# A change to a kernel

A Trainium2 kernel in raw Bass for eight cores. Each change is traced through the code before it is run; then its result is given, and at the end why.

## The inputs

From the reference program:

~~~python
D_MODEL = 1024
BATCH = 16
SEQ = 4096
DEPTH = 1
POOL_GROUPS = 4
POOL_WINDOWS = (2, 4, 8, 16)
POOL_WIDTH = D_MODEL // 2
POOL_GROUP_DIM = POOL_WIDTH // POOL_GROUPS
N_HEADS = 8
QK_NOPE_DIM = 128
QK_ROPE_DIM = 64
V_DIM = 128
Q_LORA = D_MODEL // 4
KV_LORA = D_MODEL // 8
QK_DIM = QK_NOPE_DIM + QK_ROPE_DIM
ROPE_THETA = 10000.0
Q_BLOCK = 128
D_FF = 4 * D_MODEL
EPS = 1e-6
IN_COLS = POOL_WIDTH + Q_LORA + KV_LORA + QK_ROPE_DIM + 2 * D_MODEL
SPLITS = tuple(np.cumsum([POOL_WIDTH, Q_LORA, KV_LORA, QK_ROPE_DIM, D_MODEL]).tolist())
def setup_inputs(seed: int = 0) -> dict:
    key = jax.random.key(seed)
    ks = jax.random.split(key, 24)
    L, D = DEPTH, D_MODEL
    def w(k, shape, fan_in):
        return jax.random.normal(k, shape, jnp.float32) * fan_in ** -0.5
    def gain(k, shape):
        return 1.0 + 0.01 * jax.random.normal(k, shape, jnp.float32)
    x = jax.random.normal(ks[0], (BATCH, SEQ, D), jnp.float32)
    offsets = jax.random.randint(ks[1], (BATCH, 1), 0, 1024, jnp.int32)
    positions = (jnp.arange(SEQ, dtype=jnp.int32)[None, :] + offsets).astype(jnp.int32)
    return {
        "x": x,
        "positions": positions,
        "g_mix": gain(ks[2], (L, D)),
        "w_in": w(ks[3], (L, D, IN_COLS), D),
        "b_gate": 0.01 * jax.random.normal(ks[4], (L, 2 * D), jnp.float32),
        "pool_w": w(ks[5], (L, POOL_GROUPS, POOL_GROUP_DIM, POOL_GROUP_DIM), POOL_GROUP_DIM),
        "pool_scale": gain(ks[6], (L, POOL_WIDTH)),
        "w_pool_proj": w(ks[7], (L, POOL_WIDTH, D), POOL_WIDTH),
        "g_q": gain(ks[8], (L, Q_LORA)),
        "w_uq": w(ks[9], (L, Q_LORA, N_HEADS * QK_DIM), Q_LORA),
        "g_kv": gain(ks[10], (L, KV_LORA)),
        "w_ukv": w(ks[11], (L, KV_LORA, N_HEADS * (QK_NOPE_DIM + V_DIM)), KV_LORA),
        "w_attn_proj": w(ks[12], (L, N_HEADS * V_DIM, D), N_HEADS * V_DIM),
        "w_out": w(ks[13], (L, D, D), D),
        "g_mlp": gain(ks[14], (L, D)),
        "w_mlp_in": w(ks[15], (L, D, D_FF), D),
        "w_mlp_out": w(ks[16], (L, D_FF, D), D_FF),
        "g_final": gain(ks[17], (D,)),
    }
~~~

## The kernel

This version passes the check below. Parts that the changes do not touch are left out, as marked.

~~~python
import math
import numpy as np
import concourse.bass as bass
import concourse.mybir as mybir
from concourse.bass_utils import run_bass_kernel_spmd
F32 = mybir.dt.float32
BF16 = mybir.dt.bfloat16
I32 = mybir.dt.int32
U8 = mybir.dt.uint8
ALU = mybir.AluOpType
AF = mybir.ActivationFunctionType
D = 1024
T = 512
NH = 8
NP = NH // 2
EPS = 1e-6
SCALE = 1.0 / math.sqrt(192.0)
NSLOT = 5
N_CORES = 8
C_GMIX, C_GMLP, C_GFIN, C_PSC, C_GQ, C_GKV, C_BG, C_INVF, C_SGN, C_EPS, NCOL = 0, 8, 16, 24, 28, 30, 31, 47, 48, 49, 50
HOST_PIECES = ([("z", i) for i in range(5)] + [("g", i) for i in range(8)] + [("wqr", 0)]
               + [("wo", i) for i in range(4)] + [("w1", i) for i in range(16)] + [("w2", i) for i in range(16)])
MADE_PIECES = [("wqa", 0)] + [("wpp", i) for i in range(2)] + [("wvo", i) for i in range(4)]
WSC = {p: i for i, p in enumerate(HOST_PIECES + MADE_PIECES)}
ZSETS = [[4, 5], [6, 7], [8], [0, 1], [2, 3]]
ZORDER = [4, 5, 6, 7, 8, 0, 1, 2, 3]
def lhs_piece(W, colsets):
    K = W.shape[0]
    kc = K // 128
    out = np.zeros((128, 2048), np.float32)
    blocks = [W[:, cs].reshape(kc, 128, 128).transpose(1, 0, 2) for cs in colsets]
    arr = np.stack(blocks, axis=1).reshape(128, -1)
    out[:, : arr.shape[1]] = arr
    return out
def host_prep(inp):
# ... lines 36 to 97 left out
    invcnt = np.tile((1.0 / np.arange(1, 17, dtype=np.float32))[None, :], (128, 1)).astype(np.float32)
    return dict(wst=wst, A1=A1, A2=A2, A3=A3, A4=A4, poolwt=poolwt, wpp=wpp, cols=cols, ident=ident, tri=tri,
                invcnt=invcnt)
def build(nseq=2, nch=8):
    S_LEN = nch * T
    NTOK = nseq * S_LEN
    NCHUNK = nseq * nch
    nc = bass.Bass("TRN2", target_bir_lowering=False)
    x_d = nc.dram_tensor("x", [NCHUNK, 128, 8 * T], F32, kind="ExternalInput").ap()
    pos_d = nc.dram_tensor("pos", [1, NTOK], I32, kind="ExternalInput").ap()
    wst_d = nc.dram_tensor("wst", [len(HOST_PIECES), 128, 2048], F32, kind="ExternalInput").ap()
    A1_d = nc.dram_tensor("A1", [128, 2048], F32, kind="ExternalInput").ap()
    A2_d = nc.dram_tensor("A2", [128, 1024], F32, kind="ExternalInput").ap()
    A3_d = nc.dram_tensor("A3", [128, 1024], F32, kind="ExternalInput").ap()
    A4_d = nc.dram_tensor("A4", [128, 8192], F32, kind="ExternalInput").ap()
    poolwt_d = nc.dram_tensor("poolwt", [128, 512], F32, kind="ExternalInput").ap()
    wpp_d = nc.dram_tensor("wpp", [128, 4096], F32, kind="ExternalInput").ap()
    cols_d = nc.dram_tensor("cols", [128, NCOL], F32, kind="ExternalInput").ap()
    ident_d = nc.dram_tensor("ident", [128, 128], F32, kind="ExternalInput").ap()
    tri_d = nc.dram_tensor("tri", [128, 128], F32, kind="ExternalInput").ap()
    invcnt_d = nc.dram_tensor("invcnt", [128, 16], F32, kind="ExternalInput").ap()
    out_d = nc.dram_tensor("out", [NCHUNK, 128, 8 * T], F32, kind="ExternalOutput").ap()
    wsc_d = nc.dram_tensor("wsc", [len(WSC), 128, 2048], BF16).ap()
    ctxs = []
    def sb(name, shape, dt):
        cm = nc.sbuf_tensor(name, shape, dt)
        ctxs.append(cm)
        return cm.__enter__()
    def ps(name, shape, dt):
        cm = nc.psum_tensor(name, shape, dt)
        ctxs.append(cm)
        return cm.__enter__()
    def sem(name):
        cm = nc.semaphore("s_" + name)
        ctxs.append(cm)
        return cm.__enter__()
    ring = sb("ring", [128, NSLOT * 2048], BF16)
    X = [sb("X%d" % i, [128, 8, T], F32) for i in range(2)]
# ... lines 136 to 164 left out
    banks = [psS[:, i, :] for i in range(4)] + [psO[:, i, :] for i in range(2)] + [psJ[:, i, :] for i in range(2)]
    def V(t, off, nbytes, dt):
        return t[:, off:off + nbytes].bitcast(dt)
    fT = V(fTu, 0, 32768, BF16).rearrange("p (g t) -> p g t", g=32)
    uT = V(fTu, 0, 8448, F32).rearrange("p (g t) -> p g t", g=4)
# ... lines 170 to 177 left out
    PT = [V(PTu, 2048 * i, 2048, BF16).rearrange("p (e t) -> p e t", e=2) for i in range(4)]
    NPT = 4
# ... lines 180 to 191 left out
    poolwts = V(rbufu, 4096, 1024, BF16).rearrange("p (g c) -> p g c", g=4)
    A1s = hT2[:, 0:4, :].rearrange("p a (b r) -> p (a b) r", r=256)
    A2s = hT2[:, 4:6, :].rearrange("p a (b c) -> p (a b) c", c=128)
    A3s = hT2[:, 6:8, :].rearrange("p a (b c) -> p (a b) c", c=128)
    wppf = gts[:].rearrange("p a t -> p (a t)").bitcast(F32).rearrange("p (g n) -> p g n", g=4)
    wppb = X[1][:, 0:4, :].rearrange("p a t -> p (a t)").bitcast(BF16).rearrange("p (g n) -> p g n", g=4)
    wpps = X[1][:, 4:8, :].rearrange("p a t -> p (a t)").bitcast(BF16).rearrange("p (q j g m) -> p q j g m", q=2, j=4, g=4)
    zdst = [uT[:, g, 16:528] for g in range(4)] + [cq[:, 0, :], cq[:, 1, :], ckv, kr, krs]
    def col(i):
        return cols[:, i:i + 1]
    class Eng:
        def __init__(self, e):
            self.e, self.met, self.held = e, {}, None
        def wait_ge(self, sem, val):
            if val <= self.met.get(sem.name, 0):
                return
            self.met[sem.name] = val
            if self.held:
                self.e.wait_ge(*self.held)
            self.held = (sem, val)
        def flush(self):
            if self.held:
                self.e.wait_ge(*self.held)
            self.held = None
            return self.e
        def go(self, ins):
            held, self.held = self.held, None
            if held:
                ins._wait_ge(*held)
            return ins
    pe, dve, act, pool, sp = Eng(nc.tensor), Eng(nc.vector), Eng(nc.scalar), Eng(nc.gpsimd), Eng(nc.sync)
    xsem, osem, psem = sem("x"), sem("out"), sem("pos")
    rsem = [sem("ring%d" % s) for s in range(NSLOT)]
    GROUP = {"z": 1, "g": 2, "wqr": 1, "wo": 4, "w1": 4, "w2": 4, "wqa": 1, "wpp": 2, "wvo": 4}
    gsem = {(k, i): sem("w_%s%d" % (k, i)) for k, i in HOST_PIECES + MADE_PIECES if i % GROUP[k] == 0}
    csem = {(k, i): gsem[(k, i - i % GROUP[k])] for k, i in HOST_PIECES + MADE_PIECES}
    s_cols, s_inv, s_ident, s_tri, s_poolw, s_wppf = [sem(n) for n in
        ("cols", "invcnt", "ident", "tri", "poolwt", "wpp_in")]
    s_A1, s_A2, s_A3, s_A4 = sem("A1"), sem("A2"), sem("A3"), [sem("A4_%d" % i) for i in range(4)]
    s_const, s_bgh = sem("const"), sem("bgh")
    s_wqam, s_wqae, s_wvm, s_wvD, s_wvA = [sem(n) for n in ("wqa_mm", "wqa_ev", "wvo_mm", "wvo_evD", "wvo_evA")]
    s_wpsc, s_wpm, s_wpe = sem("wpp_scaled"), sem("wpp_mm"), sem("wpp_ev")
    zmm, zA, zD = sem("z_mm"), sem("z_evA"), sem("z_evD")
    sqs, ssqmm, lnq, rst = sem("lat_sq"), sem("lat_mm"), sem("lat_ln"), sem("lat_rstd")
    gmm, gev = sem("gate_mm"), sem("gate_ev")
    posd, s_posi, phas, phsub, trig = sem("posf"), sem("posi"), sem("phase"), sem("phase_sub"), sem("trig")
    cqns, ckvns, ktr, ckvt = sem("cqn"), sem("ckvn"), sem("ktr_mm"), sem("ckvtok")
    kts, kt2s, krd = sem("kt1"), sem("kt2"), sem("kr")
    qamm, qaA, qaD = sem("qabs_mm"), sem("qabs_evA"), sem("qabs_evD")
    qrmm, rts, qrs = sem("qr_mm"), sem("rt"), sem("qr")
    halos, padd, pst, pxt, hcp, dadd, dxt, dhc = [sem(n) for n in
        ("halo_in", "pool_addP", "pooled", "pool_edgeP", "halo_outP", "pool_addD", "pool_edgeD", "halo_outD")]
    smm, exps, pvmm, esad, finmm, fln, frc, ocA, ocD, ots = [sem(n) for n in
        ("s_mm", "exp", "pv_mm", "esum", "fin_mm", "fin_ln", "fin_rec", "o_evA", "o_evD", "oT")]
    gpl, gvo, gtt, yts = sem("gp_mm"), sem("gv_mm"), sem("gate_mul"), sem("yT")
    womm, woad = sem("wo_mm"), sem("x_add")
    n1sq, n1mm, n1ln, n1rs, n1h = [sem("n1_" + n) for n in ("sq", "mm", "ln", "rstd", "h")]
    n2sq, n2mm, n2ln, n2rs, n2h = [sem("n2_" + n) for n in ("sq", "mm", "ln", "rstd", "h")]
    nfsq, nfmm, nfln, nfrs, nfo = [sem("nf_" + n) for n in ("sq", "mm", "ln", "rstd", "out")]
    m1mm, rel, fsD, fsP = sem("m1_mm"), sem("relu"), sem("fT_D"), sem("fT_P")
    m2mm, m2ad = sem("m2_mm"), sem("x_add2")
    NKB = [4 * (ci % nch) + 4 for ci in range(NCHUNK)]
    NU = [NP * n for n in NKB]
    U0 = [sum(NU[:ci]) for ci in range(NCHUNK + 1)]
    TAIL = (8, 24)
    def mlp_upto(ci, u):
        return (512 - sum(TAIL)) * (u + 1) // NU[ci] if 1 <= ci < NCHUNK else 0
    def mlp1_done(m):
        return min(m, 256) // 8
    def mlp2_done(m):
        return max(m - 256, 0) // 32
    def slot_items(ci):
        out = []
        for u in range(NU[ci]):
            p, kb = divmod(u, NKB[ci])
            out.append(("s", u))
            if p >= 1 and kb == min(2, NKB[ci] - 1):
                out.append(("f", p - 1))
            if u == NU[ci] // 4 and ci + 1 < NCHUNK:
                out.append(("n", 0))
        out.append(("f", NP - 1))
        return out
    ITEMS = [slot_items(ci) for ci in range(NCHUNK)]
    SLOT = [{it: k % 2 for k, it in enumerate(ITEMS[ci])} for ci in range(NCHUNK)]
    P1JOBS = ([("z", n) for n in range(5)] + [("n2", 0)] + [("z", n) for n in range(5, 9)] + [("ss", 0), ("ss", 1)]
              + [("g", n) for n in range(8)] + [("kt", 0)] + [("qa", h) for h in range(8)]
              + [("g", n) for n in range(8, 12)] + [("qr", n) for n in range(8)] + [("g", n) for n in range(12, 16)])
    P1BANK = {j: k % 8 for k, j in enumerate(P1JOBS)}
    PIECES = []
    for ci in range(NCHUNK + 1):
        if ci < NCHUNK:
            PIECES += [(ci, "z", i) for i in range(5)] + [(ci, "g", i) for i in range(4)] + [(ci, "wqa", 0)]
            PIECES += [(ci, "g", 4), (ci, "g", 5), (ci, "wqr", 0), (ci, "g", 6), (ci, "g", 7)]
        if ci >= 1:
            PIECES += [(ci, "w1", i) for i in range(16)] + [(ci, "w2", i) for i in range(16)]
        if ci < NCHUNK:
            PIECES += [(ci, "wpp", 0), (ci, "wvo", 0), (ci, "wvo", 1), (ci, "wpp", 1), (ci, "wvo", 2), (ci, "wvo", 3)]
            PIECES += [(ci, "wo", i) for i in range(4)]
    PAT = {p: g for g, p in enumerate(PIECES)}
    def z_out(n, ci):
        return (zD, 5 * ci + n // 2 + 1) if n % 2 == 0 else (zA, 4 * ci + n // 2 + 1)
    def qabs_out(h, ci):
        return (qaA, 4 * ci + h // 2 + 1) if h % 2 == 0 else (qaD, 4 * ci + h // 2 + 1)
    def ft_out(fc, ci):
        return (fsP, 10 * ci + fc // 3 + 1) if fc % 3 == 2 else (fsD, 22 * ci + fc + 1 - (fc + 1) // 3)
    def piece_free(g):
        ci, kind, i = PIECES[g]
        if kind == "z":
            return zmm, 9 * ci + [2, 4, 5, 7, 9][i]
        if kind == "g":
            return gmm, 16 * ci + 2 * i + 2
        if kind == "wqa":
            return qamm, 8 * ci + 8
        if kind == "wqr":
            return qrmm, 8 * ci + 8
        if kind == "w1":
            return m1mm, 32 * (ci - 1) + 2 * i + 2
        if kind == "w2":
            return m2mm, 16 * (ci - 1) + i + 1
        if kind == "wpp":
            return gpl, 8 * ci + 4 * i + 4
        if kind == "wvo":
            return gvo, 8 * ci + 2 * i + 2
        return womm, 8 * ci + 2 * i + 2
    def load_x_norm(ci):
        if ci >= 3:
            sp.wait_ge(osem, 16 * (ci - 2))
        if ci == 1:
            sp.wait_ge(n1h, 8)
        sp.flush().dma_start(out=X[max(ci - 1, 0) % 2][:].rearrange("p a t -> p (a t)"), in_=x_d[ci]).then_inc(xsem, 16)
    def load_x_residual(ci):
        if ci + 1 < NCHUNK:
            sp.wait_ge(n1h, 8 * (ci + 2))
        else:
            sp.wait_ge(osem, 16 * (ci - 1))
        sp.flush().dma_start(out=X[ci % 2][:].rearrange("p a t -> p (a t)"), in_=x_d[ci]).then_inc(xsem, 16)
    def x_norm_in(ci):
        return xsem, 16 * (2 * ci if ci else 1)
    def x_residual_in(ci):
        return xsem, 16 * (2 * ci + 3 if ci + 1 < NCHUNK else 2 * NCHUNK)
    def load_pos(ci):
        if ci >= 1:
            sp.wait_ge(yts, 8 * ci)
        sp.flush().dma_start(out=posi, in_=pos_d[0:1, ci * T:(ci + 1) * T].partition_broadcast(128)).then_inc(psem, 16)
    def store(ci):
        sp.wait_ge(nfo, 8 * ci + 8)
        sp.flush().dma_start(out=out_d[ci], in_=X[ci % 2][:].rearrange("p a t -> p (a t)")).then_inc(osem, 16)
    def load_piece(g):
        s = g % NSLOT
        if g >= NSLOT:
            sp.wait_ge(*piece_free(g - NSLOT))
        sp.wait_ge(csem[PIECES[g][1:]], 16 * GROUP[PIECES[g][1]])
        sp.flush().dma_start(out=ring[:, s * 2048:(s + 1) * 2048], in_=wsc_d[WSC[PIECES[g][1:]]]).then_inc(rsem[s], 16)
    def sp_program():
        load_x_norm(0)
# ... lines 347 to 361 left out
        for g, (ci, kind, i) in enumerate(PIECES):
            load_piece(g)
            if (kind, i) == ("z", 4) and ci + 1 < NCHUNK:
                load_x_norm(ci + 1)
            if (ci == 0 and (kind, i) == ("wpp", 0)) or (1 <= ci < NCHUNK and (kind, i) == ("w2", 8)):
                load_x_residual(ci)
            if (kind, i) == ("wo", 3):
# ... lines 369 to 375 left out
    def take(b, gives):
        if b in freed_by:
            pe.wait_ge(*freed_by[b])
        freed_by[b] = gives
    def piece(ci, kind, i):
        g = PAT[(ci, kind, i)]
        s = g % NSLOT
        pe.wait_ge(rsem[s], 16 * (g // NSLOT + 1))
        return ring[:, s * 2048:(s + 1) * 2048]
    def chain(b, lhs, rhs, done):
        n = len(lhs)
        for k in range(n):
            ins = pe.go(nc.tensor.matmul(out=banks[b], lhsT=lhs[k], rhs=rhs[k], start=(k == 0), stop=(k == n - 1)))
        ins.then_inc(done, 1)
    def pe_z(ci, n):
        zp = [0, 0, 1, 1, 2, 3, 3, 4, 4][n]
        j = ZSETS[zp].index(ZORDER[n])
        b = P1BANK[("z", n)]
        take(b, z_out(n, ci))
        rv = piece(ci, "z", zp).rearrange("p (j k m) -> p j k m", j=2, k=8)
        pe.wait_ge(n1h, 8 * ci + 8)
        chain(b, [rv[:, j, kc, :] for kc in range(8)], [hT1[:, kc, :] for kc in range(8)], zmm)
    def pe_gate(ci, n):
        b = P1BANK[("g", n)]
        take(b, (gev, 16 * ci + n + 1))
        gv = piece(ci, "g", n // 2).rearrange("p (j k m) -> p j k m", j=2, k=8)
        chain(b, [gv[:, n % 2, kc, :] for kc in range(8)], [hT1[:, kc, :] for kc in range(8)], gmm)
    def pe_n1_sum(ci, b):
        pe.wait_ge(s_const, 1)
        pe.wait_ge(n1sq, 4 * ci + 4)
        chain(b, [onesb[:]] * 8, [sqA[:, kc, :] for kc in range(8)], n1mm)
    def pe_n2_sum(ci):
        b = P1BANK[("n2", 0)]
        take(b, (n2ln, ci + 1))
        pe.wait_ge(n2sq, 4 * ci + 4)
        chain(b, [onesb[:]] * 8, [sqB[:, kc, :] for kc in range(8)], n2mm)
    def pe_nf_sum(ci, b):
        take(b, (nfln, ci + 1))
        pe.wait_ge(nfsq, 4 * ci + 4)
        chain(b, [onesb[:]] * 8, [sqA[:, kc, :] for kc in range(8)], nfmm)
    def pe_latent_sums(ci):
        for i, sl in enumerate(((0, 1), (2,))):
            b = P1BANK[("ss", i)]
            take(b, (lnq, 2 * ci + i + 1))
            pe.wait_ge(sqs, 2 * ci + i + 1)
            chain(b, [onesb[:] for _ in sl], [sq[:, k, :] for k in sl], ssqmm)
    def pe_ktrans(ci):
        c = ci % nch
        b = P1BANK[("kt", 0)]
        take(b, (ckvt, ci + 1))
        pe.wait_ge(ckvns, ci + 1)
        for i in range(4):
            ins = pe.go(nc.tensor.transpose(out=banks[b].bitcast(BF16)[:, i * 128:(i + 1) * 128],
                        in_=ckvnT[:, c * T + i * 128:c * T + (i + 1) * 128], identity=identb[:]))
        ins.then_inc(ktr, 1)
    def pe_qabs(ci):
        wv = piece(ci, "wqa", 0).rearrange("p (k h c) -> p k h c", k=2, h=8)
        pe.wait_ge(cqns, 2 * ci + 2)
        for h in range(NH):
            b = P1BANK[("qa", h)]
            take(b, qabs_out(h, ci))
            chain(b, [wv[:, rc, h, :] for rc in range(2)], [cqnT[:, rc, :] for rc in range(2)], qamm)
    def pe_qr(ci):
        wv = piece(ci, "wqr", 0).rearrange("p (j k m) -> p j k m", j=8, k=2)
        for n in range(8):
            j, i = divmod(n, 2)
            b = P1BANK[("qr", n)]
            take(b, (rts, 8 * ci + n + 1))
            chain(b, [wv[:, 4 * i + j, rc, :] for rc in range(2)], [cqnT[:, rc, :] for rc in range(2)], qrmm)
    def pe_mlp(ci, m):
        if m < 256:
            fc, kc = divmod(m, 8)
            b = 6 + fc % 2
            if kc == 0:
                take(b, (rel, 32 * ci + fc + 1))
                pe.wait_ge(n2h, 8 * ci + 8)
            rv = piece(ci + 1, "w1", fc // 2).rearrange("p (j k m) -> p j k m", j=2, k=8)
            ins = pe.go(nc.tensor.matmul(out=banks[b], lhsT=rv[:, fc % 2, kc, :], rhs=hT2[:, kc, :], start=(kc == 0),
                        stop=(kc == 7)))
            if kc == 7:
                ins.then_inc(m1mm, 1)
        else:
            d, kc = divmod(m - 256, 32)
            b = 6 + d % 2
            if kc == 0:
                take(b, (m2ad, 8 * ci + d + 1))
            if d == 0:
                pe.wait_ge(*ft_out(kc, ci))
            rv = piece(ci + 1, "w2", 2 * d + kc // 16).rearrange("p (k m) -> p k m", k=16)
            ins = pe.go(nc.tensor.matmul(out=banks[b], lhsT=rv[:, kc % 16, :], rhs=fT[:, kc, :], start=(kc == 0),
                        stop=(kc == 31)))
            if kc % 16 == 15:
                ins.then_inc(m2mm, 1)
    def pe_attention(ci):
        c = ci % nch
        nkb = NKB[ci]
        u0 = U0[ci]
        items = iter(ITEMS[ci])
        def scores(u):
            p, kb = divmod(u, nkb)
            off = max(0, kb - 4 * c) * 128
            b = 2 * SLOT[ci][("s", u)]
            for e in range(2):
                take(b + e, (exps, u0 + u + 1))
                pe.wait_ge(*qabs_out(2 * p + e, ci))
            if kb == 0:
                pe.wait_ge(qrs, 4 * ci + p + 1)
            if u == 0:
                pe.wait_ge(krd, ci + 1)
                pe.wait_ge(ckvt, ci + 1)
                pe.wait_ge(s_const, 2)
            for e in range(2):
                pe.go(nc.tensor.matmul(out=banks[b + e][:, off:512], lhsT=ckvnT[:, kb * 128:(kb + 1) * 128],
                      rhs=qabs[:, 2 * p + e, off:512], start=True, stop=False))
                if kb >= 4 * c:
                    pe.go(nc.tensor.matmul(out=banks[b + e][:, off:off + 128], lhsT=identb[:], rhs=maskb[:],
                          start=False, stop=False))
            for e in range(2):
                ins = pe.go(nc.tensor.matmul(out=banks[b + e][:, off:512],
                            lhsT=kr2[64 * e:64 * e + 64, kb * 128:(kb + 1) * 128],
                            rhs=qr[64 * e:64 * e + 64, p, off:512], start=False, stop=True))
            ins.then_inc(smm, 1)
        def row_sums(p):
            b = 2 * SLOT[ci][("f", p)]
            for e in range(2):
                take(b + e, (fln, NP * ci + p + 1))
            pe.wait_ge(s_const, 3)
            pe.wait_ge(esad, u0 + (p + 1) * nkb)
            for e in range(2):
                ins = pe.go(nc.tensor.matmul(out=banks[b + e], lhsT=onesf[:], rhs=esum[p % 2][:, e, :], start=True,
                            stop=True))
            ins.then_inc(finmm, 1)
        def upto(last):
            for kind, i in items:
                if kind == "s":
                    scores(i)
                elif kind == "f":
                    row_sums(i)
                else:
                    b = 2 * SLOT[ci][("n", 0)]
                    take(b, (n1ln, ci + 2))
                    take(b + 1, (n1ln, ci + 2))
                    pe_n1_sum(ci + 1, b)
                if (kind, i) == last:
                    return
        upto(("s", 0))
        for u in range(NU[ci]):
            p, kb = divmod(u, nkb)
            off = max(0, kb - 4 * c) * 128
            if u + 1 < NU[ci]:
                upto(("s", u + 1))
            for m in range(mlp_upto(ci, u - 1) if u else 0, mlp_upto(ci, u)):
                pe_mlp(ci - 1, m)
            if kb == 0:
                take(4, (ocA, NP * ci + p + 1))
                take(5, (ocD, NP * ci + p + 1))
            pe.wait_ge(exps, u0 + u + 1)
            for e in range(2):
                ins = pe.go(nc.tensor.matmul(out=banks[4 + e][:, off:512], lhsT=ckvtok[:, kb, :],
                            rhs=PT[(u0 + u) % NPT][:, e, off:512], start=(kb == 0), stop=(kb == nkb - 1)))
            ins.then_inc(pvmm, 1)
        if ci:
            for m in range(512 - sum(TAIL), 512 - TAIL[1]):
                pe_mlp(ci - 1, m)
        upto(("f", NP - 1))
        if ci:
            for m in range(512 - TAIL[1], 512):
                pe_mlp(ci - 1, m)
    def pe_gate_phase(ci):
        for mc in range(8):
            b0, b1 = 2 * (mc % 4), 2 * (mc % 4) + 1
            wpv = piece(ci, "wpp", mc // 4).rearrange("p (j g m) -> p j g m", j=4, g=4)
            take(b0, (gtt, 16 * ci + 2 * mc + 1))
            chain(b0, [wpv[:, mc % 4, g, :] for g in range(4)], [pooledT[:, g, :] for g in range(4)], gpl)
            wvv = piece(ci, "wvo", mc // 2).rearrange("p (j h m) -> p j h m", j=2, h=8)
            take(b1, (gtt, 16 * ci + 2 * mc + 2))
            pe.wait_ge(ots, NP * ci + NP)
            chain(b1, [wvv[:, mc % 2, h, :] for h in range(8)], [oT[:, h, :] for h in range(8)], gvo)
            if mc == 3 and ci >= 1:
                pe_nf_sum(ci - 1, 0)
    def pe_wout(ci):
        for d in range(8):
            wv = piece(ci, "wo", d // 2).rearrange("p (j k m) -> p j k m", j=2, k=8)
            take(d, (woad, 8 * ci + d + 1))
            for k in range(8):
                pe.wait_ge(yts, 8 * ci + k + 1)
                ins = pe.go(nc.tensor.matmul(out=banks[d], lhsT=wv[:, d % 2, k, :], rhs=yT[:, k, :], start=(k == 0),
                            stop=(k == 7)))
            ins.then_inc(womm, 1)
    def pe_program():
        pe.wait_ge(s_A1, 16)
        pe.wait_ge(s_A2, 16)
        for n in range(4):
            rc, hg = divmod(n, 2)
            take(n, (s_wqae, n + 1))
            for i in range(4):
                ins = pe.go(nc.tensor.matmul(out=banks[n][:, i * 128:(i + 1) * 128],
                            lhsT=A1s[:, hg * 4 + i, rc * 128:(rc + 1) * 128], rhs=A2s[:, hg * 4 + i, :],
                            start=True, stop=True))
            ins.then_inc(s_wqam, 1)
        pe.wait_ge(s_poolw, 16)
        for n in range(8):
            g, nh = divmod(n, 2)
            b = (4 + n) % 8
            take(b, (s_wpe, n + 1))
            pe.wait_ge(s_wpsc, g + 1)
            pe.go(nc.tensor.matmul(out=banks[b], lhsT=poolwts[:, g, :], rhs=wppb[:, g, nh * 512:(nh + 1) * 512],
                  start=True, stop=True)).then_inc(s_wpm, 1)
        pe.wait_ge(s_A3, 16)
        for q in range(4):
            pe.wait_ge(s_A4[q], 16)
        for n in range(16):
            h, nh = divmod(n, 2)
            b = (4 + n) % 8
            take(b, (s_wvD if (h + nh) % 2 == 0 else s_wvA, h + 1))
            pe.go(nc.tensor.matmul(out=banks[b], lhsT=A3s[:, h, :], rhs=A4s[:, h, nh * 512:(nh + 1) * 512],
                  start=True, stop=True)).then_inc(s_wvm, 1)
        take(0, (n1ln, 1))
        pe_n1_sum(0, 0)
        pe.wait_ge(s_ident, 16)
        for ci in range(NCHUNK):
            for n in range(5):
                pe_z(ci, n)
            if ci >= 1:
                pe_n2_sum(ci - 1)
            for n in range(5, 9):
                pe_z(ci, n)
# ... lines 603 to 607 left out
            for n in range(8, 12):
                pe_gate(ci, n)
            pe_qr(ci)
            for n in range(12, 16):
                pe_gate(ci, n)
            pe_attention(ci)
            pe_gate_phase(ci)
            pe_wout(ci)
        pe_n2_sum(NCHUNK - 1)
        for m in range(512):
            pe_mlp(NCHUNK - 1, m)
        pe_nf_sum(NCHUNK - 1, 0)
    def act_z(ci, n):
        zi = ZORDER[n]
        if zi < 4:
            act.wait_ge(halos, ci + 1)
        act.wait_ge(zmm, 9 * ci + n + 1)
        act.go(nc.scalar.activation(out=zdst[zi], in_=banks[P1BANK[("z", n)]], func=AF.Copy)).then_inc(zA, 1)
    def act_gate(ci, n):
        mc, i = divmod(n, 2)
        if ci == 0:
            act.wait_ge(s_bgh, 1)
            act.wait_ge(s_wpsc, 4)
        else:
            act.wait_ge(gtt, 16 * ci)
        act.wait_ge(gmm, 16 * ci + n + 1)
        act.go(nc.scalar.activation(out=gts[:, 8 * i + mc, :], in_=banks[P1BANK[("g", n)]], func=AF.Tanh,
               scale=0.5, bias=bgh[:, 8 * i + mc:8 * i + mc + 1])).then_inc(gev, 1)
    def act_rstd(src, mm, k, ln, rs_):
        act.wait_ge(mm, k + 1)
        act.go(nc.scalar.activation(out=rstdn[:], in_=src, func=AF.Ln, scale=1.0 / D, bias=col(C_EPS))).then_inc(ln, 1)
        act.wait_ge(ln, k + 1)
        act.go(nc.scalar.activation(out=rstdn[:], in_=rstdn[:], func=AF.Exp, scale=-0.5)).then_inc(rs_, 1)
    def act_n2_squares(ci):
        for k in range(4):
            act.wait_ge(woad, 8 * ci + 2 * k + 2)
            act.go(nc.scalar.activation(out=sqB[:, 2 * k:2 * k + 2, :], in_=X[ci % 2][:, 2 * k:2 * k + 2, :],
                   func=AF.Square)).then_inc(n2sq, 1)
    def act_nf_squares(ci):
        for k in range(4):
            act.wait_ge(m2ad, 8 * ci + 2 * k + 2)
            act.go(nc.scalar.activation(out=sqA[:, 2 * k:2 * k + 2, :], in_=X[ci % 2][:, 2 * k:2 * k + 2, :],
                   func=AF.Square)).then_inc(nfsq, 1)
    def act_relu(ci, fc):
        if fc >= 3:
            act.wait_ge(*ft_out(fc - 3, ci))
        act.wait_ge(m1mm, 32 * ci + fc + 1)
        act.go(nc.scalar.activation(out=rbuf[fc % 3], in_=banks[6 + fc % 2], func=AF.Relu)).then_inc(rel, 1)
    def act_attention(ci):
        c = ci % nch
        nkb = NKB[ci]
        u0 = U0[ci]
        items = iter(ITEMS[ci])
        def upto(last):
            for kind, i in items:
                b = 2 * SLOT[ci][(kind, i)]
                if kind == "s":
                    off = max(0, i % nkb - 4 * c) * 128
                    if u0 + i >= NPT:
                        act.wait_ge(pvmm, u0 + i + 1 - NPT)
                        act.wait_ge(esad, u0 + i + 1 - NPT)
                    act.wait_ge(smm, u0 + i + 1)
                    act.go(nc.scalar.activation(out=PT[(u0 + i) % NPT][:, :, off:512], in_=psS[:, b:b + 2, off:512],
                           func=AF.Exp, scale=SCALE)).then_inc(exps, 1)
                elif kind == "f":
                    n = NP * ci + i
                    if n >= 1:
                        act.wait_ge(ots, n)
                    act.wait_ge(finmm, n + 1)
                    act.go(nc.scalar.activation(out=rs, in_=psS[:, b:b + 2, :], func=AF.Ln)).then_inc(fln, 1)
                    act.wait_ge(fln, n + 1)
                    act.go(nc.scalar.activation(out=rs, in_=rs, func=AF.Exp, scale=-1.0)).then_inc(frc, 1)
                else:
                    act_rstd(banks[b], n1mm, ci + 1, n1ln, n1rs)
                if (kind, i) == last:
                    return
        upto(("s", 0))
        for u in range(NU[ci]):
            p, kb = divmod(u, nkb)
            if u + 1 < NU[ci]:
                upto(("s", u + 1))
            for fc in range(mlp1_done(mlp_upto(ci, u - 1) if u else 0), mlp1_done(mlp_upto(ci, u))):
                act_relu(ci - 1, fc)
            if kb == nkb - 1:
                n = NP * ci + p
                if n >= 1:
                    act.wait_ge(ots, n)
                act.wait_ge(pvmm, u0 + u + 1)
                act.go(nc.scalar.activation(out=osb[:, 0, :], in_=banks[4], func=AF.Copy)).then_inc(ocA, 1)
        upto(("f", NP - 1))
    def act_program():
        for n in range(16):
            h, nh = divmod(n, 2)
            if (h + nh) % 2 == 1:
                act.wait_ge(s_wvm, n + 1)
                act.go(nc.scalar.activation(out=stg[:, 2 * nh:2 * nh + 2, :, h, :],
                       in_=banks[(4 + n) % 8].rearrange("p (q j m) -> p q j m", q=2, j=2), func=AF.Copy
                       )).then_inc(s_wvA, 1)
        act.wait_ge(s_cols, 16)
        act_rstd(banks[0], n1mm, 0, n1ln, n1rs)
        act.wait_ge(csem[("wvo", 0)], 64)
        for ci in range(NCHUNK):
            act_z(ci, 1)
            act_z(ci, 3)
            act.wait_ge(zD, 5 * ci + 1)
            act.wait_ge(zA, 4 * ci + 1)
            if ci:
                act.wait_ge(ots, NP * ci)
            act.go(nc.scalar.activation(out=sq[:, 0:2, :], in_=cq[:, :, :], func=AF.Square)).then_inc(sqs, 1)
            act.wait_ge(zD, 5 * ci + 2)
            act.go(nc.scalar.activation(out=sq[:, 2, :], in_=ckv, func=AF.Square)).then_inc(sqs, 1)
            act_z(ci, 5)
            act_z(ci, 7)
            if ci:
                act_rstd(banks[P1BANK[("n2", 0)]], n2mm, ci - 1, n2ln, n2rs)
            for i, n in enumerate((256, 128)):
                act.wait_ge(ssqmm, 2 * ci + i + 1)
                act.go(nc.scalar.activation(out=rstd[:, i, :], in_=banks[P1BANK[("ss", i)]], func=AF.Ln,
                       scale=1.0 / n, bias=col(C_EPS))).then_inc(lnq, 1)
                act.wait_ge(lnq, 2 * ci + i + 1)
                act.go(nc.scalar.activation(out=rstd[:, i, :], in_=rstd[:, i, :], func=AF.Exp, scale=-0.5
                       )).then_inc(rst, 1)
            for n in range(4):
                act_gate(ci, n)
            for i, tv in enumerate((ts_, tc_)):
                act.wait_ge(phsub, 2 * ci + i + 1)
                act.go(nc.scalar.activation(out=tv, in_=tv, func=AF.Sin,
                       scale=(col(C_SGN) if i == 0 else float(2 * np.pi * (1 - 1e-6))))).then_inc(trig, 1)
            for n in range(4, 8):
                act_gate(ci, n)
            for h in range(0, NH, 2):
                act.wait_ge(qamm, NH * ci + h + 1)
                act.go(nc.scalar.activation(out=qabs[:, h, :], in_=banks[P1BANK[("qa", h)]], func=AF.Copy
                       )).then_inc(qaA, 1)
            for n in range(8, 16):
                act_gate(ci, n)
            act.wait_ge(qrs, 4 * ci + 4)
            act.wait_ge(cqns, 2 * ci + 2)
            act.wait_ge(ckvns, ci + 1)
            act.wait_ge(krd, ci + 1)
            act_attention(ci)
            if ci:
                act_nf_squares(ci - 1)
                act_rstd(banks[0], nfmm, ci - 1, nfln, nfrs)
            act.wait_ge(gvo, 8 * ci + 8)
            act_n2_squares(ci)
            if ci:
                act.wait_ge(nfo, 8 * ci)
        act_rstd(banks[P1BANK[("n2", 0)]], n2mm, NCHUNK - 1, n2ln, n2rs)
        for fc in range(32):
            act_relu(NCHUNK - 1, fc)
        act_nf_squares(NCHUNK - 1)
        act_rstd(banks[0], nfmm, NCHUNK - 1, nfln, nfrs)
    def dve_h(dst, ci, xb, k, gcol, done):
        dve.go(nc.vector.scalar_tensor_tensor(out=dst[:, k, :], in0=X[xb][:, k, :], scalar=col(gcol + k),
               in1=rstdn[:], op0=ALU.mult, op1=ALU.mult)).then_inc(done, 1)
    def dve_z(ci, n):
        zi = ZORDER[n]
        if zi < 4:
            dve.wait_ge(halos, ci + 1)
        dve.wait_ge(zmm, 9 * ci + n + 1)
        dve.go(nc.vector.tensor_copy(out=zdst[zi], in_=banks[P1BANK[("z", n)]])).then_inc(zD, 1)
    def pooled_of(ci, g, last):
        dve.go(nc.vector.scalar_tensor_tensor(out=pooledT[:, g, :], in0=last[:, 16:528], scalar=1.0 / 2 ** (g + 1),
               in1=uT[:, g, 16:528], op0=ALU.mult, op1=ALU.subtract)).then_inc(pst, 1)
    def dve_pool_group(ci, g):
        w = 2 ** (g + 1)
        n0 = 3 * ci + (0 if g == 0 else 1)
        src = uT[:, g, :]
        bufs = [sAD, sBD]
        dve.wait_ge(*z_out(5 + g, ci))
        if g == 1:
            dve.wait_ge(pst, 4 * ci + 3)
            if ci % nch == 0:
                dve.wait_ge(dxt, (ci // nch) * 4 + 2)
        for k in range(g + 1):
            sh, lo = 2 ** k, 2 ** (k + 1) - 1
            if k:
                dve.wait_ge(dadd, n0 + k)
            dve.go(nc.vector.tensor_tensor(out=bufs[k % 2][:, lo:528], in0=src[:, lo:528], in1=src[:, lo - sh:528 - sh],
                   op=ALU.add)).then_inc(dadd, 1)
            src = bufs[k % 2]
        dve.wait_ge(dadd, n0 + g + 1)
        pooled_of(ci, g, src)
        if ci % nch == 0:
            other = bufs[(g + 1) % 2]
            n = (ci // nch) * 4 + 2 * g
            if ci == 0:
                dve.wait_ge(s_inv, 16)
            dve.go(nc.vector.tensor_tensor(out=other[:, 0:w - 1], in0=src[:, 16:16 + w - 1], in1=invcnt[:, 0:w - 1],
                   op=ALU.mult)).then_inc(dxt, 1)
            dve.wait_ge(pst, 4 * ci + 3 + g)
            dve.wait_ge(dxt, n + 1)
            dve.go(nc.vector.tensor_tensor(out=pooledT[:, g, 0:w - 1], in0=other[:, 0:w - 1],
                   in1=uT[:, g, 16:16 + w - 1], op=ALU.subtract)).then_inc(dxt, 1)
        dve.go(nc.vector.tensor_copy(out=halo[:, 16 * g:16 * (g + 1)], in_=uT[:, g, 512:528])).then_inc(dhc, 1)
    def dve_qr(ci, j):
        n = 4 * ci + j
        if n >= 1:
            dve.wait_ge(qrs, n)
        for i, (rt, tv) in enumerate(((rt1, tc_), (rt2, ts_))):
            dve.wait_ge(qrmm, 8 * ci + 2 * j + i + 1)
            dve.go(nc.vector.tensor_tensor(out=rt, in0=banks[P1BANK[("qr", 2 * j + i)]], in1=tv, op=ALU.mult
                   )).then_inc(rts, 1)
    def dve_mlp_square(ci, fc):
        if fc % 3 != 2:
            dve.wait_ge(rel, 32 * ci + fc + 1)
            dve.go(nc.vector.tensor_tensor(out=fT[:, fc, :], in0=rbuf[fc % 3], in1=rbuf[fc % 3], op=ALU.mult
                   )).then_inc(fsD, 1)
    def dve_mlp_add(ci, d):
        Xd = X[ci % 2][:, d, :]
        dve.wait_ge(m2mm, 16 * ci + 2 * d + 2)
        dve.go(nc.vector.tensor_tensor(out=Xd, in0=banks[6 + d % 2], in1=Xd, op=ALU.add)).then_inc(m2ad, 1)
    def dve_nf(ci, k):
        dve.wait_ge(nfrs, ci + 1)
        dve.wait_ge(m2ad, 8 * ci + k + 1)
        dve_h(X[ci % 2], ci, ci % 2, k, C_GFIN, nfo)
    def dve_attention(ci):
        c = ci % nch
        nkb = NKB[ci]
        u0 = U0[ci]
        u_n1 = NU[ci] // 4 + 1
        u_fin = min(3, nkb - 1)
        def normalise(p):
            n = NP * ci + p
            dve.wait_ge(ocA, n + 1)
            dve.wait_ge(ocD, n + 1)
            dve.wait_ge(frc, n + 1)
            dve.go(nc.vector.tensor_tensor(out=oT[:, 2 * p:2 * p + 2, :], in0=osb, in1=rs, op=ALU.mult)).then_inc(ots, 1)
        def mlp(m0, m1):
            for fc in range(mlp1_done(m0), mlp1_done(m1)):
                dve_mlp_square(ci - 1, fc)
            for d in range(mlp2_done(m0), mlp2_done(m1)):
                dve_mlp_add(ci - 1, d)
        for u in range(NU[ci]):
            p, kb = divmod(u, nkb)
            off = max(0, kb - 4 * c) * 128
            es, pt = esum[p % 2], PT[(u0 + u) % NPT]
            dve.wait_ge(exps, u0 + u + 1)
            if kb == 0:
                if NP * ci + p >= 2:
                    dve.wait_ge(finmm, NP * ci + p - 1)
                dve.go(nc.vector.tensor_copy(out=es, in_=pt)).then_inc(esad, 1)
            else:
                dve.wait_ge(esad, u0 + u)
                dve.go(nc.vector.tensor_tensor(out=es[:, :, off:512], in0=es[:, :, off:512], in1=pt[:, :, off:512],
                       op=ALU.add)).then_inc(esad, 1)
            if p >= 1 and kb == u_fin:
                normalise(p - 1)
            mlp(mlp_upto(ci, u - 1) if u else 0, mlp_upto(ci, u))
            if kb == nkb - 1:
                n = NP * ci + p
                if n >= 1:
                    dve.wait_ge(ots, n)
                dve.wait_ge(pvmm, u0 + u + 1)
                dve.go(nc.vector.tensor_copy(out=osb[:, 1, :], in_=banks[5])).then_inc(ocD, 1)
            if ci + 1 < NCHUNK and u_n1 <= u < u_n1 + 4:
                dve.wait_ge(n1rs, ci + 2)
                for k in range(2 * (u - u_n1), 2 * (u - u_n1) + 2):
                    dve_h(hT1, ci + 1, ci % 2, k, C_GMIX, n1h)
        normalise(NP - 1)
        if ci:
            mlp(512 - sum(TAIL), 512)
    def dve_program():
        nc.vector.memset(onesb[:], 1.0).then_inc(s_const, 1)
        dve.wait_ge(s_tri, 16)
        dve.go(nc.vector.tensor_scalar(out=maskb[:], in0=trib[:], scalar1=-1.0, scalar2=30000.0, op0=ALU.add,
               op1=ALU.mult)).then_inc(s_const, 1)
        nc.vector.memset(onesf[:], 1.0).then_inc(s_const, 1)
        dve.wait_ge(s_cols, 16)
        dve.go(nc.vector.tensor_scalar(out=bgh[:], in0=cols[:, C_BG:C_BG + 16], scalar1=0.5, scalar2=None,
               op0=ALU.mult)).then_inc(s_bgh, 1)
        dve.wait_ge(s_wppf, 16)
        for g in range(4):
            dve.go(nc.vector.tensor_scalar(out=wppb[:, g, :], in0=wppf[:, g, :], scalar1=col(C_PSC + g), scalar2=None,
                   op0=ALU.mult)).then_inc(s_wpsc, 1)
        for n in range(4):
            rc, hg = divmod(n, 2)
            dve.wait_ge(s_wqam, n + 1)
            dve.go(nc.vector.tensor_copy(out=wqas[:, rc, hg * 4:(hg + 1) * 4, :],
                   in_=banks[n].rearrange("p (h c) -> p h c", h=4))).then_inc(s_wqae, 1)
        for n in range(8):
            g, nh = divmod(n, 2)
            dve.wait_ge(s_wpm, n + 1)
            dve.go(nc.vector.tensor_copy(out=wpps[:, nh, :, g, :],
                   in_=banks[(4 + n) % 8].rearrange("p (j m) -> p j m", j=4))).then_inc(s_wpe, 1)
        for n in range(16):
            h, nh = divmod(n, 2)
            if (h + nh) % 2 == 0:
                dve.wait_ge(s_wvm, n + 1)
                dve.go(nc.vector.tensor_copy(out=stg[:, 2 * nh:2 * nh + 2, :, h, :],
                       in_=banks[(4 + n) % 8].rearrange("p (q j m) -> p q j m", q=2, j=2))).then_inc(s_wvD, 1)
        dve.wait_ge(*x_norm_in(0))
        dve.wait_ge(n1rs, 1)
        for k in range(8):
            dve_h(hT1, 0, 0, k, C_GMIX, n1h)
        dve.wait_ge(csem[("wvo", 0)], 64)
        for ci in range(NCHUNK):
            c = ci % nch
# ... lines 907 to 958 left out
            for mc in range(8):
                for i in range(2):
# ... lines 961 to 964 left out
                    dve.go(nc.vector.scalar_tensor_tensor(out=t12[mc % 2][i], in0=gts[:, 8 * i + mc, :], scalar=1.0,
                           in1=banks[2 * (mc % 4) + i], op0=ALU.add, op1=ALU.mult)).then_inc(gtt, 1)
                if ci and mc >= 4:
                    dve_nf(ci - 1, 2 * (mc - 4))
                    dve_nf(ci - 1, 2 * (mc - 4) + 1)
# ... lines 970 to 1015 left out
    def pool_n1_squares(ci):
        pool.wait_ge(*x_norm_in(ci))
        xb = max(ci - 1, 0) % 2
        if ci >= 3:
            pool.wait_ge(nfmm, ci - 2)
        if ci >= 1:
            pool.wait_ge(n1mm, ci)
        for k in range(4):
            pool.go(nc.gpsimd.tensor_tensor(out=sqA[:, 2 * k:2 * k + 2, :], in0=X[xb][:, 2 * k:2 * k + 2, :],
                    in1=X[xb][:, 2 * k:2 * k + 2, :], op=ALU.mult)).then_inc(n1sq, 1)
    def pool_mlp_square(ci, fc):
        if fc % 3 == 2:
            pool.wait_ge(rel, 32 * ci + fc + 1)
            pool.go(nc.gpsimd.tensor_tensor(out=fT[:, fc, :], in0=rbuf[fc % 3], in1=rbuf[fc % 3], op=ALU.mult
                    )).then_inc(fsP, 1)
# ... lines 1031 to 1045 left out
        for ci in range(NCHUNK):
# ... lines 1047 to 1100 left out
_CACHE = {}
def kernel(**inputs):
    x = np.asarray(inputs["x"], np.float32)
    pos = np.asarray(inputs["positions"], np.int32)
    B, SL, _ = x.shape
# ... lines 1106 to 1124 left out
~~~

## The check

Each version is built for the chip and then run in the instruction-level simulator with its race detector on. The run must end, and the outputs must be finite and agree with the reference within bounds. A version can fail by a data race, a semaphore race, a deadlock, NaN or inf, wrong values, a read of memory that it has not written, or a refusal by the build. The simulator fills memory that was never written with NaN and refuses most reads of bytes that still belong to an earlier tile. The race detector takes semaphore waits and drains, with what follows from them, as order. Queue order serves between TensorE's matmuls and transposes, except in the row-tile case below; on another engine it does not order a compute instruction's write after an earlier compute instruction's read, whatever the distance. It also counts as data races, when nothing orders them, two engines on one PSUM bank and 32-partition quadrant, reads included; two matmuls from different row tiles of one tiling mode into one bank and quadrant; and two Pool instructions in which different Q7 cores both read or both write the same 16 partitions, the cores being counted from each operand's start partition. A wait on an engine's compute instruction covers its earlier compute instructions. Most reads of SBUF or PSUM bytes last written under another tensor's name are refused, padding included.

## Change 1, to the kernel above

~~~diff
--- before.py
+++ after.py
@@ -265,9 +265,9 @@
         for u in range(NU[ci]):
             p, kb = divmod(u, NKB[ci])
             out.append(("s", u))
-            if p >= 1 and kb == min(2, NKB[ci] - 1):
+            if p >= 1 and kb == min(3, NKB[ci] - 3):
                 out.append(("f", p - 1))
-            if u == NU[ci] // 4 and ci + 1 < NCHUNK:
+            if u == NU[ci] // 4 + 1 and ci + 1 < NCHUNK:
                 out.append(("n", 0))
         out.append(("f", NP - 1))
         return out
@@ -490,6 +490,13 @@
                 if kb >= 4 * c:
                     pe.go(nc.tensor.matmul(out=banks[b + e][:, off:off + 128], lhsT=identb[:], rhs=maskb[:],
                           start=False, stop=False))
+            if u % 2:
+                rotary(u - 1)
+                rotary(u)
+        def rotary(u):
+            p, kb = divmod(u, nkb)
+            off = max(0, kb - 4 * c) * 128
+            b = 2 * SLOT[ci][("s", u)]
             for e in range(2):
                 ins = pe.go(nc.tensor.matmul(out=banks[b + e][:, off:512],
                             lhsT=kr2[64 * e:64 * e + 64, kb * 128:(kb + 1) * 128],
@@ -518,12 +525,12 @@
                     pe_n1_sum(ci + 1, b)
                 if (kind, i) == last:
                     return
-        upto(("s", 0))
+        upto(("s", 1))
         for u in range(NU[ci]):
             p, kb = divmod(u, nkb)
             off = max(0, kb - 4 * c) * 128
-            if u + 1 < NU[ci]:
-                upto(("s", u + 1))
+            if u % 2 == 0 and u + 2 < NU[ci]:
+                upto(("s", u + 3))
             for m in range(mlp_upto(ci, u - 1) if u else 0, mlp_upto(ci, u)):
                 pe_mlp(ci - 1, m)
             if kb == 0:
@@ -681,11 +688,11 @@
                     act_rstd(banks[b], n1mm, ci + 1, n1ln, n1rs)
                 if (kind, i) == last:
                     return
-        upto(("s", 0))
+        upto(("s", 1))
         for u in range(NU[ci]):
             p, kb = divmod(u, nkb)
-            if u + 1 < NU[ci]:
-                upto(("s", u + 1))
+            if u % 2 == 0 and u + 2 < NU[ci]:
+                upto(("s", u + 3))
             for fc in range(mlp1_done(mlp_upto(ci, u - 1) if u else 0), mlp1_done(mlp_upto(ci, u))):
                 act_relu(ci - 1, fc)
             if kb == nkb - 1:
@@ -826,8 +833,8 @@
         c = ci % nch
         nkb = NKB[ci]
         u0 = U0[ci]
-        u_n1 = NU[ci] // 4 + 1
-        u_fin = min(3, nkb - 1)
+        u_n1 = NU[ci] // 4 + 2
+        u_fin = 3
         def normalise(p):
             n = NP * ci + p
             dve.wait_ge(ocA, n + 1)
~~~

### Trace

1. The diff, hunk by hunk.
- `slot_items`: item `("f", p-1)` moves to `kb == min(3, NKB-3)`; `("n", 0)` moves to `u == NU//4 + 1`. This alters `ITEMS`, `SLOT` and so banks 0-3.
- `scores`: the two 64-row matmuls with `smm` go to a new `rotary`, called for u-1 and u when u is odd.
- PE loop: `upto(("s", 1))` first, then `upto(("s", u + 3))` at even u.
- ACT loop: the same schedule.
- DVE: `u_n1 = NU//4 + 2`, `u_fin = 3`.

2. Item order and slots. NKB is a multiple of 4, so u and kb share parity. With NKB=4, f sits after kb=1; with NKB>=8, after kb=3; n sits after u=NKB+1. All are odd, so no item comes between s(2i) and s(2i+1), and `k % 2` puts a pair in different slots.
- NKB=4: s4:0, s5:1, f0:0, n:1, s6:0, s7:1.
- NKB=8: s8:0, s9:1, n:0, s10:1, s11:0, f0:1, s12:0, s13:1.
The two open pairs therefore hold four different banks.

3. Accumulation. Each bank gets `start=True` from its own first matmul, perhaps the mask, then the rotary add. Does the second unit's `start=True` clear the first unit's bits? The Trainium skill's PSUM page limits the clearing to the bank written, and the banks differ. `rotary` recomputes `p, kb, off, b` from its own u, so the columns match. This closes.

4. Row tiles. `rotary` uses partitions 0-63 into bank b and 64-127 into b+1; the other unit of the pair uses the other two banks. No two row tiles of one mode meet in a bank. The first full-height matmul is in another tiling mode. `smm` still rises once per unit, in unit order: rotary(u-1), then rotary(u). ACT's `smm >= u0+i+1` names the right unit.

5. Operands of the delayed matmuls. The `qrs`, `krd`, `ckvt` and `s_const` waits sit in `scores(u)` at kb=0 or u=0, both even, before either rotary of the pair. `take` also comes before each bank's first matmul. Covered.

6. First trips. PE: s0, s1; at u=0 s2, s3, PV0; u=1 PV1; u=2 s4, s5, PV2. s2 takes the slot freed by `exps` u0+1, s3 by u0+2. ACT: exp0, exp1; at u=0 exp2, exp3; at u=2 exp4, exp5. Does ACT wait on a PV that PE has not reached? exp4 needs `pvmm >= u0+1` and exp5 `u0+2`: PV0 and PV1, both ahead of s4 on PE. In general exp(u+3) needs PV(u-1), issued at step u-1, and esad of unit u-1. Four PT buffers suffice exactly, and `act.wait_ge(pvmm, ...)` with `esad` guards each overwrite.

7. f with NKB=8. f0 follows s11, which is the target at u=8, so f0 runs at u=10 on PE and ACT, before s12. PE waits `esad >= u0+8`, that is DVE unit 7, whose own needs are earlier. Its slot 1 was last s10, freed by exp10, which ACT does at u=8. s13 then takes f0's banks and waits `fln`; ACT does f0 before exp12. DVE `normalise(0)` at u=11 waits `frc`, produced at ACT step 10. No cycle.

8. f with NKB=4. f0 follows s5 and runs at u=4 with n, s6, s7. `esad >= u0+4` is unit 3, done without anything from step 4. Slot 0 was s4, freed by exp4 at ACT step 2. The n item takes slot 1 after exp5. ACT runs f0, n, exp6, exp7; exp7 needs PV3, issued at PE step 3. `normalise(0)` is at u=7, before `osb[:, 1, :]` is rewritten there; ACT's copy waits `ots`. ACT's f1 at u=8 waits ots from that normalise(0) at DVE u=7, which needs exp7, `frc` from step 4 and the `osb` copies of u=3 (`ocA`, `ocD`). Closed.

9. The last trip. NU is a multiple of 4, so u=NU-4 targets s(NU-1), an odd unit, and its rotary calls are issued. For NU=16: u=12 processes f2, s14, s15; u=14 does nothing; then `upto(("f", NP - 1))`. No unit is left without its rotary, and f is not stranded. With no n in chunk 15 the alternation still holds.

10. The n item. Before, it followed s(NKB) and ran at step NKB; now it follows s(NKB+1), the target at step NKB-2, and still runs at step NKB. Its place against the MLP matmuls stands, and so does the need for `n1sq`. The Pool calls are left out, but this need moves to no earlier step. DVE reads `rstdn` from step NKB+2 after `n1rs`, so ACT has run n. `hT1` is rewritten after n1mm, which follows the z and gate matmuls on PE; `n1rs` carries that order.

11. Does the DVE delay starve SP? `load_x_residual` after w2 piece 8 waits for all `n1h`, now at step NKB+5. The tightest chunk is ci=8: NU=16, 30 MLP matmuls per step, n1h done at step 9. Piece 9 is needed at m=256+144=400, step 13. DVE step 9 needs nothing from PE step 13. In chunk 0 the load follows wpp 0, used after attention. No deadlock.

12. The MLP interleave. PE does `mlp[u]` after its `upto`, ACT its relus after its `upto`, as before. At even u ACT's new exp(u+3) waits on PV(u-1) and esad unit u-1; DVE reaches that unit after mlp step u-2, whose relus ACT already issued. At ci=8 step 8 runs m=240-269, so `ft_out` reaches kc=13, whose relu is much earlier. No cycle.

13. Shared buffers. `rs` is rewritten by f only after `ots >= n`; `esum[p%2]` only after `finmm >= n-1`, which is f(p-2), run in the previous head pair. `rstdn` is next written by the nf step, after nfmm, behind m2ad increments that DVE issues after its n1h reads. These orders survive.

14. Weighing. No fault was found. The riskiest new access is the score write of s(u+2), s(u+3) into all four banks with f or n in the rotation; `take(b + e, (exps, u0 + u + 1))`, with ACT walking the same `ITEMS`, closes it. The remaining risk lies in left-out Pool lines. The forecast is a pass.

Verdict before the run: it passes the check (chance of passing: 88 in 100).

### Result

The version passed the check. It also gave the right result on a Trainium2 chip.

## Why change 1 passed

A near version deadlocked:

~~~text
DeadlockException: Deadlock detected!
simulate(): machine quiescent with 22 timeline(s) still parked — deadlock:
  core 0 I-111: parked on SemWait { wait: SyncWait { sync_type: semaphore, id: 198, ant_name: Some("s_gp_mm"), wait_mode: sem_ge_imm, wait_value: Some(4), wait_reg: None }, receive_overhead_ns: 0 }
  core 0 I-13648: parked on SemWait { wait: SyncWait { sync_type: semaphore, id: 193, ant_name: Some("s_fin_ln"), wait_mode: sem_ge_imm, wait_value: Some(4), wait_reg: None }, receive_overhead_ns: 29 }
[cut]
~~~

From that version to this one:

~~~diff
--- before.py
+++ after.py
@@ -266,5 +266,5 @@
             p, kb = divmod(u, NKB[ci])
             out.append(("s", u))
-            if p >= 1 and kb == 3:
+            if p >= 1 and kb == min(3, NKB[ci] - 3):
                 out.append(("f", p - 1))
             if u == NU[ci] // 4 + 1 and ci + 1 < NCHUNK:
~~~

The delicate edit is where `("f", p - 1)` stands when `NKB[ci]` is 4. PE and ACT now advance two score units at a time, and at u=12 `upto(("s", u + 3))` stops at s15. Here `kb == min(3, NKB[ci] - 3)` gives kb 1, so f2 follows s13 and ACT runs it at u=12, before s14.

With `kb == 3`, f2 follows s15 and is left for the final `upto(("f", NP - 1))` after the loop. In chunk 0, DVE's `normalise(2)` at u=15 waits `frc` 3, which ACT's f2 would raise. ACT first stands at its u=15 copy, on `act.wait_ge(ots, n)` with n=3, which only `normalise(2)` raises. This cycle follows from the code; the lines that would show ACT and DVE parked are cut.

The two printed waits fit. DVE adds unit 15 before `normalise(2)`, so PE finishes f2 and f3. In that order f3 holds banks 0 and 1, and the gate phase's `take` of bank 0 then waits `s_fin_ln` 4. The `s_gp_mm` 4 wait is likely SP's, for `wpp` 0 to be freed.

The trace in hindsight. The forecast was right. Step 9 decided it: f2 runs at u=12 and "f is not stranded". Steps 7 and 8 give the matching `frc` and `ots` orders for the early heads, but the last `ots` 3 wait at u=15 was not followed; f2 at u=12 puts `frc` 3 ahead of it. Step 14 ranked the bank rotation as riskiest; the near version broke at f's place in the list instead. One sentence of step 13 is too wide: in chunk 0 `if ci:` skips the nf step, so `rstdn` is next written by the n2 step of chunk 1, after `n2mm`, which PE issues behind its `n1h` wait in `pe_z`; the order still holds. The ranking in step 14 also left a doubt on left-out Pool lines; the simulator run and the right chip result settle that doubt for this version.

To carry over. When engines walk a shared item list in larger strides, check at the shortest list and last group that each item still runs before the in-loop waits on its result.
